# A change to a kernel

A Trainium2 kernel in raw Bass. Each change is traced through the code before it is run; then its result is given, and at the end why.

## The inputs

From the reference program:

~~~python
D_MODEL = 1024
BATCH = 1
SEQ = 256
DEPTH = 2
HEAD_DIM = 64
MIX_WIDTH = D_MODEL
N_HEADS_A = (MIX_WIDTH // 2) // (2 * HEAD_DIM)
DV_A = 2 * HEAD_DIM
N_HEADS_B = (MIX_WIDTH // 2) // HEAD_DIM
DILATED_PATTERNS = ((128, 1), (512, 4), (2048, 16))
N_HEADS_C = (MIX_WIDTH // 2) // HEAD_DIM
MOBA_BLOCK = 256
MOBA_TOPK = 3
MOBA_Q_CHUNK = 16
N_HEADS_D = (MIX_WIDTH // 2) // HEAD_DIM
FORGET_BIAS_INIT = 4.0
Q_BLOCK = 128
NUM_BUCKETS = 32
MAX_DISTANCE = 128
N_BIAS_HEADS = max(N_HEADS_A + N_HEADS_B, N_HEADS_C)
D_FF = -(-8 * D_MODEL // (3 * 256)) * 256
LN_EPS = 1e-5
DEEPNORM_ALPHA = (2 * DEPTH) ** 0.25
DEEPNORM_BETA = (8 * DEPTH) ** -0.25
ATTN_SCALE = HEAD_DIM ** -0.5
AB_SIZES = [N_HEADS_A * 2 * HEAD_DIM, N_HEADS_A * 2 * HEAD_DIM, N_HEADS_A * DV_A,
            N_HEADS_B * HEAD_DIM, N_HEADS_B * HEAD_DIM, N_HEADS_B * HEAD_DIM]
CD_SIZES = [N_HEADS_C * HEAD_DIM] * 3 + [N_HEADS_D * HEAD_DIM] * 3 + [N_HEADS_D]
IN_AB = sum(AB_SIZES)
def setup_inputs(seed=0):
    out = dict(first_inputs(seed))
    for name, value in second_inputs(seed + 1).items():
        if name != "x":
            out[name + "_2"] = value
    return out
def setup_inputs(seed=0):
    import zlib
    import numpy as np
    out = dict(_drawn_inputs(seed))
    spreads = {}
    factors = {'b_ada': 2.987,
     'diff_subln_g': 8.0,
     'forget_b': 24.696,
     'ssd_conv_b_2': 3.359,
     's5_a_re_2': 64.0,
     's5_b_re_2': 2.892,
     's5_b_im_2': 2.887,
     's5_c_re_2': 2.883,
     's5_c_im_2': 2.886,
     's5_b_glu_2': 8.0,
     'attn_q_norm_2': 8.0,
     'attn_k_norm_2': 8.0,
     'attn_rel_bias_2': 8.0,
     'pool_scale_2': 3.12}
    for name, (base, spread) in spreads.items():
        noise = np.random.default_rng([zlib.crc32(name.encode()), seed]).standard_normal(out[name].shape)
        drawn = base * np.exp(spread * noise) if base else spread * noise
        out[name] = jnp.asarray(drawn.astype(out[name].dtype))
    for name, factor in factors.items():
        out[name] = (out[name] * factor).astype(out[name].dtype)
    return out
~~~

## The kernel

This version passes the check below. Parts that the changes do not touch are left out, as marked.

~~~python
from contextlib import ExitStack
import numpy as np
import concourse.bass as bass
from concourse import mybir
F32 = mybir.dt.float32
F32R = mybir.dt.float32r
BF16 = mybir.dt.bfloat16
ACT = mybir.ActivationFunctionType
ALU = mybir.AluOpType
AX = mybir.AxisListType
P = 128
T = 256
TT = T // P
D = 1024
KC = D // P
# ... lines 16 to 19 left out
RING = 3
# ... lines 21 to 23 left out
NUM_BUCKETS, MAX_DISTANCE = 32, 128
# ... lines 25 to 29 left out
TOEP = 384
# ... lines 31 to 38 left out
TR = {n: i for i, n in enumerate(["ab", "o_ab", "ff0", "cd", "o_cd", "ff1", "f1a", "even", "o_even", "f2a", "f1b",
                                  "odd", "o_odd", "f2b"])}
SUMS = {n: i for i, n in enumerate(["o_ab", "ff0", "o_cd", "ff1", "f1a", "o_even", "f2a", "f1b", "o_odd", "f2b"])}
FFN = {n: i for i, n in enumerate(["ff0", "ff1", "f1a", "f2a", "f1b", "f2b"])}
# ... lines 43 to 48 left out
def constants():
# ... lines 50 to 56 left out
    onehot = ((bucket[None, :] == np.arange(NUM_BUCKETS)[:, None]) & (d >= 0)).astype(np.float32)
# ... lines 58 to 68 left out
def build_program(nc, a, out):
    ctx = ExitStack()
    with ctx:
# ... lines 72 to 75 left out
        bank = [ctx.enter_context(nc.psum_tensor(f"bank{i}", [P, 512], F32)) for i in range(8)]
# ... lines 77 to 81 left out
        hH = sb("hH", [P, KC, T], F32R)
        hL = sb("hL", [P, KC, T], F32R)
# ... lines 84 to 87 left out
        ident = sb("ident", [P, P])
# ... lines 89 to 102 left out
        lnS = sb("lnS", [P, 4, 16])
# ... lines 104 to 116 left out
        bias = carve(mix, 6144, 12, T)
# ... lines 118 to 120 left out
        tF = carve(mix, 1024, KC, T)
# ... lines 122 to 141 left out
        ada_out = [sem(f"ada_out{i}") for i in range(2)]
        nat_ready, tr_done, t32_ready, t32_odd, th_ready, tl_ready = (
            sem(s) for s in ("nat_ready", "tr_done", "t32_ready", "t32_odd", "th_ready", "tl_ready"))
        y_part, x_part = sem("y_part"), sem("x_part")
# ... lines 146 to 152 left out
        v_step, a_step, g_step = sem("v_step"), sem("a_step"), sem("g_step")
        setup_in, toep_out, toep_in, out_done = (sem(s) for s in ("setup_in", "toep_out", "toep_in", "out_done"))
        events = {}
        def ev(name):
            if name not in events:
                events[name] = sem("e_" + name)
            return events[name]
# ... lines 160 to 185 left out
        def toep_tile(row, heads):
            return bass.AP(toep, row * TOEP, [[1, P], [TOEP, heads], [1, T]])
# ... lines 188 to 195 left out
        def copies(name, p):
            return {"ab": p if p <= 4 else 2 * p - 4, "cd": 12 + 2 * p, "odd": 28 + 2 * p}[name]
        def shared_values(name, p):
# ... lines 199 to 205 stand in the diff
            return 7 if name == "f1a" and isinstance(i, int) and (i, tt) == (1, 0) else GU_BANK[tt]
# ... lines 207 to 213 stand in the diff
                     {s + 5 * i: [(0, 6 + i, *((0, 3), (3, 6), (6, 8))[s - 2])] for s in (2, 3, 4) for i in range(2)})
        ADA_TURN = ({3: (1, 2), 6: (0, 2), 8: (1, 3), 11: (0, 3), 13: (1, 4)}, {5: (0, 6), 10: (0, 7)})
        ADA_DONE = ({4: (1, 2), 7: (0, 2), 9: (1, 3), 12: (0, 3), 13: (1, 4)}, {6: (0, 6), 11: (0, 7)})
        ADA_LAST = (1, 5)
        BEFORE_RMS = ("f1a", "f2a", "f1b", "f2b")
        RMS = {n: i for i, n in enumerate(["f1a", "even", "f2a", "f1b", "odd", "f2b"])}
        RFFN = {n: i for i, n in enumerate(["f1a", "f2a", "f1b", "f2b"])}
# ... lines 221 to 225 left out
        mv = carve(small, 56, 2, 2)
        std = carve(small, 60, 2)
        rstd = carve(small, 62, 2)
# ... lines 229 to 242 left out
        SET = 6144
        rows = mix[0:NCOL, SET:SET + P]
        rowC = mix[0:48, SET + 128:SET + 256]
        onehot = mix[0:NUM_BUCKETS, SET + 256:SET + 640]
        addc = mix[0:20, SET + 640:SET + 1024]
        table = mix[0:NUM_BUCKETS, SET + 1024:SET + 1044]
# ... lines 249 to 295 left out
        for name in TR:
            TRD[name] = n_groups
            n_groups += {"o_ab": 2, "o_cd": 0, "o_even": 0, "o_odd": 0}.get(name, 4)
# ... lines 299 to 306 stand in the diff
        head_pick = aH[0:72, 1, 128:136]
        cumHL = aH[0:72, 0, :]
        cumH, cumL = cumHL[0:8], cumHL[64:72]
# ... lines 310 to 317 left out
        def even_pe(pe, mm, cols_unit, part, rows_half, rows_last, narrow, row_bc, keep_busy, turn_tile):
            n0, u0, o0 = START["even"], PROJ["even"], START["o_even"]
            def unit(u):
                pe.wait_ge(proj_evac, u0 + u + EVAC0 - 2)
                cols_unit((n0 + u) % RING, n0 + u, bank[4 + u % 3], "even" if u == 0 else None)
            def gate_units(lo, hi):
                for u in (6, 7):
                    first, end = max(lo - 16 * (u - 6), 0), min(hi - 16 * (u - 6), 16)
# ... lines 326 to 399 left out
            def out_half(u, tt):
                if tt == 0:
                    pe.wait_ge(tl_ready, 4 * TR["o_even"] + u + 1)
# ... lines 403 to 407 left out
            pe.wait_ge(t32_ready, T32["even"] + 2)
            pe.wait_ge(t32_odd, T32_ODD["even"] + 2)
# ... lines 410 to 415 left out
            pe.wait_ge(row_ready, ROW["even"] + 1)
# ... lines 417 to 489 left out
        def even_act(act_e, A, step, split_py, row_copy, upper_part):
# ... lines 491 to 493 left out
            def first_tap(k):
                act_e.wait_ge(proj_evac, u0 + k + 1 + EVAC0)
                for c in (2 * k, 2 * k + 1):
                    last = A(xbcT[:, c, :], xpad[:, c, 0:T], ACT.Identity, scale=cols[:, C_CONVW + c:C_CONVW + c + 1],
                             bias=cols[:, C_CONVB + c:C_CONVB + c + 1])
# ... lines 499 to 596 left out
        def even_dve(dve, step, split_py, lower_part):
            TTn, TS, STT = dve.tensor_tensor, dve.tensor_scalar, dve.scalar_tensor_tensor
# ... lines 599 to 766 left out
        def odd_pe(pe, mm, toks_unit, cols_unit, part, rows_half, row_bc, pair_scores, pair_turn, pair_values, turn_tile):
            n0, o0, G0, ready = START["odd"], START["o_odd"], PAIR0["odd"], 4 * TR["o_odd"]
# ... lines 769 to 844 left out
            turn_tile("f2b", 0)
            out_half(3, 1, (0,))
            out_half(3, 1, (1,))
        def odd_act(act_e, A, step, split_py, row_copy, pair_probs, pair_copy, pair_out, pair_direct):
# ... lines 849 to 882 left out
            for g, c in enumerate((2, 3, 6, 7)):
                last = A(t32[:, c, :], bank[6 + g // 2][:, (g % 2) * T:(g % 2) * T + T], ACT.Copy,
                         scale=cols[:, C_PSCALE + g:C_PSCALE + g + 1])
# ... lines 886 to 909 left out
        def odd_dve(dve, step, split_py, pair_maxima, pair_normalise, lower_parked, lower_direct):
            TTn, TS = dve.tensor_tensor, dve.tensor_scalar
            n0, o0, first = START["odd"], START["o_odd"], 4 * TR["o_odd"]
# ... lines 913 to 956 left out
            dve.wait_ge(th_ready, first + 1)
            TTn(aL[:], t32[:, 2:4, :], aH[:].bitcast(F32), ALU.subtract).then_inc(tl_ready, 1)
# ... lines 959 to 961 left out
            lower_parked(first + 1, 6, 2, 6).then_inc(tl_ready, 1)
            pair_normalise("odd", 2)
            lower_parked(first + 2, 0, 1, PARKED["odd"][0])
            lower_direct(1, 7).then_inc(tl_ready, 1)
            dve.wait_ge(tl_ready, first + 3)
            dve.sem_inc(o_done, 1)
# ... lines 968 to 974 left out
            dve.wait_ge(th_ready, first + 4)
            lower_direct(3, 7).then_inc(tl_ready, 1)
            dve.wait_ge(tl_ready, first + 4)
            dve.sem_inc(o_done, 1)
            dve.sem_inc(nat_ready, 2)
        POOL_WINDOWS = (2, 4, 8, 16)
        pooled = [pool_s[0][:, 0, :], pool_s[1][:, 1, :], pool_s[2][:, 2, :], pool_s[0][:, 3, :]]
        def pooling(pool, step):
# ... lines 983 to 990 left out
            for g, (w, z) in enumerate(zip(POOL_WINDOWS, pooled)):
                step(pool.tensor_scalar(z[:, 16:T], z[:, 16:T], 1.0 / w, None, ALU.mult))
                step(pool.tensor_tensor(z[:, 0:16], z[:, 0:16], poolc[:, 16 * g:16 * g + 16], ALU.mult))
                pool.tensor_tensor(z, z, uTo[:, g, :], ALU.subtract).then_inc(ev("pooled"), 1)
        block = ctx.enter_context(nc.Block())
        @block.sync
        def _(sp):
# ... lines 998 to 1040 left out
            sp.dma_start(ident[:], a["k_ident"]).then_inc(ev("first_in"), 16)
# ... lines 1042 to 1070 left out
        def _(pool):
# ... lines 1072 to 1088 left out
            load(onehot, a["k_onehot"], ev("table_in"))
            load(addc, a["k_add"], ev("table_in"))
            load(table[:, 0:12], a["rel_bias"], ev("table_in"))
            load(table[:, 12:20], a["rel_bias"][:, 0:8], ev("table_in"))
# ... lines 1093 to 1097 left out
            load(lower[:], a["k_lower"])
            load(upper[:], a["k_upper"])
            pool.wait_ge(ev("toep_rows"), 2)
# ... lines 1101 to 1107 stand in the diff
            pool.wait_ge(ev("first_sum"), 4)
            ada(0, 1, 3072, 16)
            pool.wait_ge(unit_used, USED0 + 3)
# ... lines 1111 to 1119 left out
            def load_ln(l, n):
                pool.dma_start(lnv[:, 0, :], a["ln_g"][l, n:n + 1, :].to_broadcast([P, D])).then_inc(ln_loaded, 16)
                pool.dma_start(lnv[:, 1, :], a["ln_b"][l, n:n + 1, :].to_broadcast([P, D])).then_inc(ln_loaded, 16)
            for l in range(2):
                pool.wait_ge(nat_ready, 2 * TR[("o_ab", "o_cd")[l]] + 2)
# ... lines 1125 to 1127 left out
                if l == 0:
                    pool.dma_start(bias[:, 0:8, :], toep_tile(12, 8)).then_inc(toep_in, 16)
# ... lines 1130 to 1156 left out
            pool.wait_ge(diag_ready, 2 * RMS["f1a"] + 2)
# ... lines 1158 to 1231 left out
            pool.wait_ge(nat_ready, 2 * TR["f2a"] + 2)
            pool.dma_start(bias[:, 0:8, :], toep_tile(20, 8)).then_inc(toep_in, 16)
            load(wpool, a["pool_w_2"][0].rearrange("g i o -> i g o"), ev("pool_in"))
            pool.wait_ge(toep_in, 48)
            pool.memset(bias[64:128, 0:8, 192:256], NEG).then_inc(ev("band_mask"), 1)
# ... lines 1237 to 1239 left out
        def _(act_e):
# ... lines 1241 to 1250 left out
            def ada_evac(slot, cnt, gdst=None, cdst=None, b=None):
                act_e.wait_ge(ada_mm[slot], cnt + 2)
                if gdst is not None:
                    A(gdst, bank[b or 7][:], ACT.Copy, bias=1.0).then_inc(ada_out[slot], 1)
                else:
                    A(cdst, bank[b or (0, 3)[slot]][:, 0:4], ACT.Copy).then_inc(ada_out[slot], 1)
            def upper_part(name, g):
# ... lines 1258 to 1261 left out
                A(hH[:, 2 * g:2 * g + 2, :], t32[:, 2 * g:2 * g + 2, :], ACT.Copy).then_inc(th_ready, 1)
# ... lines 1263 to 1291 left out
            def transposed(name, scale=None, offset=0.0, groups=4, direct=False):
                for g in range(groups):
                    if not direct:
                        if g % 2 == 0:
                            act_e.wait_ge(tr_done, TRD[name] + g + 2)
                            for c in (2 * g + 2, 2 * g + 3):
                                last = A(t32[:, c, :], bank[TURN_BANK[name][1 + g]][:, (c % 2) * T:(c % 2) * T + T], ACT.Identity,
                                         scale=scale(c), bias=offset(c) if offset else 0.0)
# ... lines 1300 to 1304 left out
                    for c in (2 * g, 2 * g + 1):
                        last = A(blocks(hH[:, c, :]), order(bank[TURN_BANK[name][g]][:, (c % 2) * T:(c % 2) * T + T]), ACT.Copy,
                                 scale=scale(c) if scale else 1.0)
                    last.then_inc(th_ready, 1)
            def mixer(name, o, l):
# ... lines 1310 to 1320 left out
                def upper_turned(g):
                    act_e.wait_ge(tr_done, TRD[o] + g + 1)
                    for c in (2 * g, 2 * g + 1):
                        last = A(blocks(hH[:, c, :] if g else aH[:, c, :]), backwards(bank[O_BANK[g]][:, (c % 2) * T:(c % 2) * T + T]), ACT.Copy,
                                 scale=cols[:, C_SUBLN:C_SUBLN + 1])
                    last.then_inc(th_ready, 1)
                def upper_parked(c, size, whole):
                    at = PARKED[name][c]
                    last = A(hH[:, c:c + size, :], t32[:, at:at + size, :], ACT.Copy)
                    if whole:
                        last.then_inc(th_ready, 1)
# ... lines 1332 to 1341 left out
                for s in range(STEPS):
# ... lines 1343 to 1358 left out
                    elif l == 1 and s == 2:
# ... lines 1360 to 1363 left out
                        A(F8[0], F8[0], ACT.Ln, bias=1.0).then_inc(ev("fd_ln"), 1)
# ... lines 1365 to 1373 left out
                    if l == 0 and s == 10:
                        act_e.wait_ge(ev("sub_part"), 1)
                        A(hstd[:, 0, 0:8], hstat[:, 0, 0:8], ACT.Sqrt, bias=eps_ln, scale=1.0 / P).then_inc(ev("sub_part"), 1)
# ... lines 1377 to 1391 left out
                pair_direct(name, 5, 5, 3).then_inc(th_ready, 1)
# ... lines 1393 to 1401 left out
                pair_direct(name, 7, 7, 3).then_inc(th_ready, 1)
                sqrt_table()
            def ffn(name, with_ada=False):
# ... lines 1405 to 1423 left out
                if name == "ff1":
                    A(s5c[:, 9, :], s5c[:, 8, :], ACT.Sin, scale=0.5).then_inc(ev("s5_sin"), 1)
# ... lines 1426 to 1500 left out
            def root(e, tt):
                act_e.wait_ge(var_ready, 2 * e + tt + 1)
                A(std[:, tt:tt + 1], mv[:, tt, 1:2], ACT.Sqrt, bias=eps_ln).then_inc(std_ready, 1)
# ... lines 1504 to 1516 stand in the diff
            def normed(name, e):
                if e != 3:
                    split_py(START[name] + 1)
# ... lines 1520 to 1522 left out
                if e == 0:
                    ada_evac(1, 5, cdst=adaC[:, 0, 28:32], b=2)
                    act_e.wait_ge(ev("joined"), 1)
# ... lines 1526 to 1538 left out
            def square(name, tt):
                if name == "f1a":
                    act_e.wait_ge(ev("x_done"), 7 + tt)
                else:
                    act_e.wait_ge(nat_ready, 2 * TR[name] + tt + 1)
                step(A(junk, x[:, tt, :], ACT.Square, scale=1.0 / 32.0, accum_out=xss[:, tt:tt + 1]))
                A(std[:, tt:tt + 1], xss[:, tt:tt + 1], ACT.Sqrt, bias=eps_rms).then_inc(ssq_ready, 1)
# ... lines 1546 to 1562 left out
            act_e.wait_ge(ev("consts"), 1)
# ... lines 1564 to 1584 left out
            def first_turned(h):
                act_e.wait_ge(ev("first_out"), 2 * h + 2)
                act_e.wait_ge(tr_done, 2 * h + 2)
                for c in (4 * h + 2, 4 * h + 3):
                    last = A(t32[:, c, :], bank[TURN_BANK["ab"][2 * h + 1]][:, (c % 2) * T:(c % 2) * T + T], ACT.Identity,
                             scale=adaC[:, 0, 8 + c:9 + c], bias=adaC[:, 0, c:c + 1])
# ... lines 1591 to 1606 left out
            for l, (p, o, f) in enumerate((("ab", "o_ab", "ff0"), ("cd", "o_cd", "ff1"))):
                joined = lambda at, e: (lambda c: lnS[:, e, at + c:at + c + 1])
# ... lines 1609 to 1614 left out
                if l == 0:
# ... lines 1616 to 1618 left out
                    A(adaC[:, 1, 16:32], bank[1][:, 0:16], ACT.Copy).then_inc(ada_out[1], 1)
# ... lines 1620 to 1641 left out
        def _(dve):
            step = Chain(dve, v_step)
            TTn, TS, STT = dve.tensor_tensor, dve.tensor_scalar, dve.scalar_tensor_tensor
            def split(slot, n):
# ... lines 1646 to 1648 left out
                TTn(wL[:, slot, :], raw[:, slot, :], wH[:, slot, :].bitcast(F32), ALU.subtract).then_inc(lo_ready, 1)
            def split_py(n):
                split(n % RING, n)
            def split_quarters(n):
                dve.wait_ge(hi_ready, n + 1)
                for half, done in enumerate((ev("lo_half"), lo_ready)):
                    at = slice(UNIT // 2 * half, UNIT // 2 * half + UNIT // 2)
                    TTn(wL[:, n % RING, at], raw[:, n % RING, at], wH[:, n % RING, at].bitcast(F32), ALU.subtract).then_inc(done, 1)
# ... lines 1657 to 1727 left out
            def pair_maxima(name, p, banks):
# ... lines 1729 to 1732 left out
                for m, (_, _, _, _, b, _) in enumerate(HEADS[name][2 * p:2 * p + 2]):
# ... lines 1734 to 1737 left out
                    for tt, (lo, hi, bb) in enumerate(((0, 128, b0), (128, 384, b1))):
                        last = dve.tensor_tensor_reduce(out=sW[:, m, lo:hi], in0=bank[banks[m]][:, lo:hi], in1=bb,
                                                        scale=-1.0, scalar=3.0e38, op0=ALU.add, op1=ALU.min,
# ... lines 1741 to 1760 left out
            def mixer(name, o, l):
                n0, G0 = START[name], PAIR0[name]
                def lower_turned(g):
                    dve.wait_ge(th_ready, 4 * TR[o] + g + 1)
# ... lines 1765 to 1768 left out
                    last.then_inc(tl_ready, 1)
# ... lines 1770 to 1772 left out
                def forget(s):
# ... lines 1774 to 1788 left out
                    elif s == 5:
                        dve.wait_ge(ev("forget_hi"), 1)
                        TTn(F8L[:, 0:128], F8[3][:, 0:128], F8H[:, 0:128].bitcast(F32), ALU.subtract)
                        TTn(F8L[:, 128:384], F8[3], F8H[:, 128:384].bitcast(F32), ALU.subtract).then_inc(ev("forget_lo"), 1)
# ... lines 1793 to 1831 left out
                if l == 1:
                    for g in range(2):
                        lower_parked(4 * TR[o] + g, 2 * g, 2, 2 * g).then_inc(tl_ready, 1)
                lower_parked(4 * TR[o] + 2, 4, 1, PARKED[name][4])
                lower_direct(5, 3).then_inc(tl_ready, 1)
                dve.wait_ge(tl_ready, 4 * TR[o] + 3)
                dve.sem_inc(o_done, 1)
# ... lines 1839 to 1849 left out
                dve.wait_ge(th_ready, 4 * TR[o] + 4)
                lower_direct(7, 3).then_inc(tl_ready, 1)
                if l == 0:
                    split_py(n0 + 16)
                dve.wait_ge(tl_ready, 4 * TR[o] + 4)
                dve.sem_inc(o_done, 1)
                dve.sem_inc(nat_ready, 2)
            def ffn(name, with_ada=False):
                n0, f = START[name], 11 * FFN[name]
                def product(i, tt):
                    dve.wait_ge(sil_done, i * 2 + (2 * f + tt + 1))
                    up = bank[gu_bank(name, i, tt)][:, UC:2 * UC]
                    if name in RFFN:
                        STT(act[:, tt, :], up, rstd[:, tt:tt + 1], sil[:, tt, :], ALU.mult, ALU.mult).then_inc(act_mul, 1)
                    else:
                        TTn(act[:, tt, :], up, sil[:, tt, :], ALU.mult).then_inc(act_mul, 1)
                def hidden(i, high, low):
                    dve.wait_ge(act_hi, i + (f + 1))
                    TTn(low, bank[ACT_BANK][:].rearrange("p (a t) -> p a t", a=2), high.bitcast(F32), ALU.subtract).then_inc(act_lo, 1)
# ... lines 1869 to 1916 left out
                if with_ada:
                    dve.wait_ge(ada_out[1], 11)
# ... lines 1919 to 1922 left out
                hidden(FC - 1, hH[:, 0:2, :], hL[:, 0:2, :])
                split_py(n0 + 33)
            def y_in(tt, h, name):
                if (tt, h) != (1, 1):
                    dve.wait_ge(y_part, 3 * SUMS[name] + 2 * tt + h + 1)
                else:
                    dve.wait_ge(unit_used, START[name] + (33 if name in FFN else 4) + USED0)
            def layer_norm(e, gate, y, first=None):
                def gated(tt, h):
                    y_in(tt, h, y)
                    at = slice(512 * h, 512 * h + 512)
                    return TTn(nat[:, tt, at], bank[SUM_BANK[y][2 * tt + h]][:], gate1[:, gate, at], ALU.mult)
# ... lines 1935 to 1941 stand in the diff
                        if tt == 0:
# ... lines 1943 to 1961 stand in the diff
            def gain(e, tt):
                if tt == 0:
                    dve.wait_ge(ln_loaded, 32 * (e + 1))
                dve.wait_ge(tr_done, TRD[LN_TR[e]] + (4 if LN_TR[e] == "cd" else 2 * tt + 2))
                step(TTn(x[:, tt, :], x[:, tt, :], lnv[:, 0, :], ALU.mult))
            def offset(e, tt):
                TTn(x[:, tt, :], x[:, tt, :], lnv[:, 1, :], ALU.add).then_inc(ev("x_done"), 1)
                if tt == 1:
                    dve.wait_ge(ev("x_done"), 2 * e + 2)
                    dve.sem_inc(ln_used, 1)
            def residual(y, last=False):
                for tt in range(TT):
                    for h in range(2):
# ... lines 1975 to 1977 left out
                        elif h == 1:
                            ins.then_inc(nat_ready, 1)
                        elif tt == 1:
                            ins.then_inc(x_part, 1)
# ... lines 1982 to 1985 left out
            def lower_piece(name, tt, half):
                c, t = slice(4 * half, 4 * half + 4), slice(tt * P, tt * P + P)
                dve.wait_ge(th_ready, 4 * TR[name] + 2 * tt + half + 1)
                TTn(hL[:, c, t], tF[:, c, t], hH[:, c, t].bitcast(F32), ALU.subtract).then_inc(tl_ready, 1)
            def rms_piece(name, tt, half, gain):
# ... lines 1991 to 1993 left out
                TTn(tF[:, c, t], bank[TURN_BANK[name][g]][:].rearrange("p (k t) -> p k t", k=4), by, ALU.mult).then_inc(t32_ready, 1)
            def rms_pieces(y, name, gain):
                residual_half(y, 0, 0)
                residual_half(y, 0, 1).then_inc(nat_ready, 1)
                rms_piece(name, 0, 0, gain)
                rms_piece(name, 0, 1, gain)
                residual_half(y, 1, 0).then_inc(x_part, 1)
                lower_piece(name, 0, 0)
                residual_half(y, 1, 1).then_inc(nat_ready, 1)
# ... lines 2003 to 2024 left out
            for s, k in ((lo_ready, LO0), (unit_used, USED0), (proj_evac, EVAC0), (nat_ready, 2), (ada_mm[0], 3),
                         (ada_mm[1], 3), (ada_out[0], 3), (ada_out[1], 3), (ada_step[0], 16), (ada_step[1], 16)):
                dve.sem_inc(s, k)
            dve.memset(rowR[:], 0.0).then_inc(ev("consts"), 1)
            dve.memset(zeros[:], 0.0).then_inc(ev("consts"), 1)
# ... lines 2030 to 2034 left out
            dve.memset(ada_b[:], 0.0).then_inc(ev("consts"), 1)
# ... lines 2036 to 2040 left out
            def first_turned(h):
                dve.wait_ge(ev("first_out"), 2 * h + 2)
                dve.wait_ge(tr_done, 2 * h + 1)
                for c in (4 * h, 4 * h + 1):
                    last = TS(t32[:, c, :], bank[TURN_BANK["ab"][2 * h]][:, (c % 2) * T:(c % 2) * T + T], adaC[:, 0, 8 + c:9 + c],
                              adaC[:, 0, c:c + 1], ALU.mult, ALU.add)
                last.then_inc(t32_ready, 1)
                lower_part(TR["ab"], 2 * h)
# ... lines 2049 to 2055 stand in the diff
            dve.tensor_copy(toepE[:, 128:383], relrow[:, 255:0:-1]).then_inc(ev("toep_rows"), 1)
            dve.tensor_tensor_reduce(out=lamrow[:, 0:64], in0=lamrow[:, 0:64], in1=lamrow[:, 64:128], scale=1.0,
                                     scalar=0.0, op0=ALU.mult, op1=ALU.add, accum_out=lam[0:1, 0:1])
            dve.tensor_tensor_reduce(out=lamrow[:, 128:192], in0=lamrow[:, 128:192], in1=lamrow[:, 192:256], scale=1.0,
                                     scalar=0.0, op0=ALU.mult, op1=ALU.add, accum_out=lam[0:1, 1:2]).then_inc(ev("lam_part"), 1)
            split_py(0)
            first_acc(1)
            first_turned(0)
# ... lines 2064 to 2076 stand in the diff
            TS(cols[:, C_SUBLN:C_SUBLN + 1], cols[:, C_SUBLN:C_SUBLN + 1], 1.0 - LAMBDA_INIT, None, ALU.mult)
            TS(cols[:, C_QN:C_QN + 1], cols[:, C_QN:C_QN + 1], ATTN_SCALE, None, ALU.mult).then_inc(ev("cols_ready"), 1)
            first_acc(3)
# ... lines 2080 to 2085 left out
            def s5_angle():
                dve.wait_ge(ev("s5_dt"), 1)
                step(TTn(th, dt, ai, ALU.mult))
                step(TS(t10, th, 1.0 / (2.0 * np.pi), ROUND_MAGIC, ALU.mult, ALU.add))
                step(TS(t10, t10, ROUND_MAGIC, None, ALU.subtract))
# ... lines 2091 to 2095 left out
                dve.sem_inc(ev("s5_angle"), 1)
# ... lines 2097 to 2115 left out
            def join(e, l, at):
                sh, sc = adaC[:, l, at:at + 8], adaC[:, l, at + 8:at + 16]
                step(TS(sc, sc, 1.0, None, ALU.add))
                step(TTn(lnS[:, e, 0:8], lnC[:, 8 * e:8 * e + 8], sc, ALU.mult))
                step(TTn(lnS[:, e, 8:16], lnC[:, 32 + 8 * e:40 + 8 * e], sc, ALU.mult))
                step(TTn(lnS[:, e, 8:16], lnS[:, e, 8:16], sh, ALU.add))
# ... lines 2122 to 2124 left out
            def normed(e, gate, y):
                name = LN_TR[e]
                if name == "cd":
# ... lines 2128 to 2134 left out
                    dve.wait_ge(ada_out[1], 12)
# ... lines 2136 to 2175 left out
        def _(pe):
# ... lines 2177 to 2186 left out
            def cols_unit(slot, n, dst, name=None):
                H, L = unit_in(slot, n)
                for ft, k in by_pairs() if name else by_halves():
                    if name and ft == 0 and k % 2 == 0:
                        pe.wait_ge(tl_ready, 4 * TR[name] + k // 2 + 1)
# ... lines 2192 to 2196 left out
            def toks_unit(slot, n, dst, name=None):
                H, L = unit_in(slot, n)
                for tt, k in by_pairs() if name else by_halves():
                    if name and tt == 0 and k % 2 == 0:
                        pe.wait_ge(tl_ready, 4 * TR[name] + k // 2 + 1)
# ... lines 2202 to 2206 left out
            def part(slot, n, dst, tokens, lo, hi, name=None):
# ... lines 2208 to 2210 left out
                for half, k in (by_pairs() if name else by_halves())[lo:hi]:
                    at, out_c = slice(half * P, half * P + P), slice(half * T, half * T + T)
                    if name and half == 0 and k % 2 == 0:
                        pe.wait_ge(tl_ready, 4 * TR[name] + k // 2 + 1)
# ... lines 2215 to 2238 left out
            def rows_last(n, first, second, name, after):
# ... lines 2240 to 2247 left out
                rows_half(a_slot, *first, 1, False, False, name, (1,)).then_inc(unit_used, 1)
                rows_half(b_slot, *second, 1, False, True, name, (1,)).then_inc(unit_used, 1)
            def ada(l, slot, cnt, gate, b=None):
                pe.wait_ge(ada_step[slot], cnt * 8 + 8)
                pe.wait_ge(ada_out[slot], cnt + 1)
# ... lines 2253 to 2260 left out
            def keep_busy(b, count):
                for _ in range(count):
                    mm(bank[b][:], zeros[:, 0:128], zeros[:, 128:640], start=True, stop=True, skip_group_check=True)
# ... lines 2264 to 2272 stand in the diff
                        b, at = k // 2, (k % 2) * T + tt * P
                    if tt and k == 4 and name in XPART:
                        pe.wait_ge(nat_ready, 2 * TR[name] + 2)
                    last = pe.transpose(bank[TURN_BANK[name][b]][:, at:at + P], x[:, tt, k * P:k * P + P], ident[:])
                    if k % 4 == 3 if name in FFN else tt and k % 2:
                        last.then_inc(tr_done, 1)
            def transposed(name):
                busy = BUSY[name] if name in BUSY else (0, 0)
                if name in ("ab", "cd"):
                    keep_busy(TURN_BANK[name][0], busy[0])
# ... lines 2283 to 2286 left out
                keep_busy(BUSY_BANK[name], busy[1])
                if name == "cd":
                    pe.wait_ge(ada_out[1], 12)
# ... lines 2290 to 2300 left out
            def split_ready(name):
                pe.wait_ge(tl_ready, 4 * TR[name] + 4)
# ... lines 2303 to 2352 left out
            def mixer(name, o, l):
                n0, u0, G0 = START[name], PROJ[name], PAIR0[name]
                def dense(lo, hi):
                    for u in range(12):
                        first, end = max(lo - 16 * u, 0), min(hi - 16 * u, 16)
# ... lines 2358 to 2383 left out
                def out_half(u, tt, sides=(0, 1)):
                    n = n0 + 12 + u
                    if tt == 0:
                        pe.wait_ge(tl_ready, 4 * TR[o] + u + 1)
                        pe.wait_ge(lo_ready, n + (LO0 + 1))
                    high, low = (aH, aL) if l == 0 and u == 0 else (hH, hL)
                    if (l, u, tt) == (0, 0, 0):
                        rows_half(n % RING, high, low, 0, 0, True, False, o, (0,))
                        pe.wait_ge(tl_ready, 4 * TR[o] + 2)
# ... lines 2393 to 2409 left out
                for s in range(STEPS):
# ... lines 2411 to 2424 left out
                    if l == 0 and s in (6, 8, 11):
                        pe.wait_ge(ada_out[0 if s == 8 else 1], 5 if s == 11 else 4)
# ... lines 2427 to 2430 left out
                if l == 0:
                    pe.wait_ge(ada_out[0], 5)
                evacuated(11)
                out_half(0, 1)
                if l == 0:
                    ada_turn(*ADA_TURN[l][13], 2)
                    pe.wait_ge(ada_out[1], 6)
# ... lines 2438 to 2447 left out
                out_half(3, 0)
                out_half(3, 1)
                if l == 0:
# ... lines 2451 to 2461 stand in the diff
                                      stop=(half == 1 and k == 3 and j == 2), skip_group_check=True)
                    if tt == 1:
                        last.then_inc(unit_used, 1)
                    elif half == 1:
                        last.then_inc(gu_ready, 1)
                def turn_act(i):
                    pe.wait_ge(act_mul, i * 2 + (2 * f + 2))
                    for tt in range(TT):
                        for ft in range(2):
                            last = pe.transpose(bank[ACT_BANK][:, ft * T + tt * P:ft * T + tt * P + P], act[:, tt, ft * P:ft * P + P], ident[:])
                    last.then_inc(act_tr, 1)
                def lower_half(slot, n, i, weights=None):
                    pe.wait_ge(lo_ready, n + (LO0 + 1))
                    pe.wait_ge(act_mul, i * 2 + (2 * f - 1))
                    half_unit(slot, 0, 0)
# ... lines 2477 to 2504 left out
                def body(i, first=False, weights=(None, None, None)):
                    n = i * 3 + (n0 - 1)
                    lower_half((n0 + 2) % RING, n, i, weights[0])
                    if first:
# ... lines 2509 to 2511 left out
                    rows_unit((n0 + 4) % RING, n + 2, aH, aL, 0, first)
# ... lines 2513 to 2515 left out
                def gate_rows(tt):
                    pe.wait_ge(ada_out[1], 11)
                    ada(0, 0, 4, True, 7)
# ... lines 2519 to 2530 stand in the diff
                else:
                    pe.wait_ge(lo_ready, n0 + (LO0 + 2))
                pe.wait_ge(tl_ready, ready + 2)
                half_unit((n0 + 1) % RING, 1, 0, n0 + (LO0 + 2))
                pe.wait_ge(tl_ready, ready + 3)
                half_unit(n0 % RING, 0, 1)
                pe.wait_ge(tl_ready, ready + 4)
                half_unit((n0 + 1) % RING, 1, 1)
                if name == "f1a":
                    tiles_apart()
                else:
                    body(1, first=True)
# ... lines 2543 to 2588 left out
                rows_half(b_slot, hH, hL, 0, 1, False, True, None, (1,)).then_inc(unit_used, 1)
# ... lines 2590 to 2607 left out
            def ada_late(b):
                pe.wait_ge(ada_step[1], b * 8 + 56)
                pe.wait_ge(ada_out[1], b + 7)
# ... lines 2611 to 2615 left out
            def first_sums(i, busy):
                for half in range(2):
# ... lines 2618 to 2623 left out
                    keep_busy(6, busy[half])
# ... lines 2625 to 2634 left out
            pe.transpose(bank[0][:, 0:8], rows_c, ident[0:8, 0:8]).then_inc(ev("c_cols"), 1)
            pe.wait_ge(ev("consts"), 2)
            keep_busy(6, 4)
            pe.wait_ge(ev("silc"), 1)
# ... lines 2639 to 2645 stand in the diff
            pe.wait_ge(ev("x_in"), 16)
            for tt in range(TT):
                for k in range(KC):
                    at = (k % 2) * T + tt * P
                    last = pe.transpose(bank[TURN_BANK["ab"][k // 2]][:, at:at + P], x[:, tt, k * P:k * P + P], ident[:])
                    if tt and k % 2:
                        last.then_inc(tr_done, 1)
            keep_busy(6, 12)
            first_sums(1, (8, 0))
            keep_busy(6, 3)
            first_cols(1)
            keep_busy(6, 10)
            first_half(0, 0)
# ... lines 2659 to 2668 stand in the diff
            keep_busy(6, 4)
            pe.wait_ge(ev("cols_ready"), 2)
            pe.wait_ge(ev("lam_part"), 3)
            mm(bank[2][:, 400:401], ones[0:1, :], lam[0:1, 5:6], start=True, stop=True).then_inc(ev("lam_part"), 1)
            keep_busy(6, 4)
            for l, (p, o, f) in enumerate((("ab", "o_ab", "ff0"), ("cd", "o_cd", "ff1"))):
# ... lines 2675 to 2678 left out
            for l, (f1, p, o, f2) in enumerate((("f1a", "even", "o_even", "f2a"), ("f1b", "odd", "o_odd", "f2b"))):
                ffn(f1, p)
                transposed(p)
                if l == 0:
                    even_pe(pe, mm, cols_unit, part, rows_half, rows_last, narrow, row_bc, keep_busy, turn_tile)
# ... lines 2684 to 2701 left out
~~~

## The check

Each version is built for the chip and then run in the instruction-level simulator with its race detector on. The run must end, and the outputs must be finite and agree with the reference within bounds. A version can fail by a data race, a semaphore race, a deadlock, NaN or inf, wrong values, a read of memory that it has not written, or a refusal by the build. The simulator fills memory that was never written with NaN and refuses most reads of bytes that still belong to an earlier tile. The race detector takes semaphore waits and drains, with what follows from them, as order. Queue order serves between TensorE's matmuls and transposes, except in the row-tile case below; on another engine it does not order a compute instruction's write after an earlier compute instruction's read, whatever the distance. It also counts as data races, when nothing orders them, two engines on one PSUM bank and 32-partition quadrant, reads included; two matmuls from different row tiles of one tiling mode into one bank and quadrant; and two Pool instructions in which different Q7 cores both read or both write the same 16 partitions, the cores being counted from each operand's start partition. A wait on an engine's compute instruction covers its earlier compute instructions. Most reads of SBUF or PSUM bytes last written under another tensor's name are refused, padding included.

## Change 1, to the kernel above

~~~diff
--- before.py
+++ after.py
@@ -199,7 +199,7 @@
             return name == "ab" and p < 4
         LEAD, STEPS = 36, 13
         PARKED = {"ab": {4: 2}, "cd": {p: p for p in range(5)}, "odd": {0: 0}}
-        TURN_BANK = {n: (0, 1, 2, 3) if n in ("ff0", "ff1") else (2, 3, 6, 7) if n == "f2a" else (4, 6, 5, 7) if n in FFN
+        TURN_BANK = {n: (0, 1, 2, 3) if n in ("ff0", "ff1") else (0, 1, 5, 7) if n == "f1a" else (2, 3, 6, 7) if n == "f2a" else (4, 6, 5, 7) if n in FFN
                      else (4, 5, 1, 7) if n == "ab" else (4, 5, 6, 7) for n in TR}
         GU_BANK, ACT_BANK = (4, 5), 6
         def gu_bank(name, i, tt):
@@ -207,7 +207,7 @@
         SUM_BANK = {n: (4, 5, 6, 7) if n in ("o_ab", "o_cd") else (0, 1, 4, 5) if n == "o_even" else (0, 1, 2, 3) for n in SUMS}
         O_BANK = (4, 5, 0, 1)
         BUSY = {"ff0": (5, 9), "cd": (2, 5), "ff1": (5, 9), "f1a": (2, 9), "even": (0, 6)}
-        BUSY_BANK = {n: 4 if n in ("ff0", "ff1") else 0 for n in TR}
+        BUSY_BANK = {n: 4 if n in ("ff0", "ff1", "f1a") else 0 for n in TR}
         ADA_STEPS = ({1: [(1, 2, 0, 4)], 2: [(1, 2, 4, 8)], 3: [(0, 2, 0, 3)], 4: [(0, 2, 3, 6)], 5: [(0, 2, 6, 8), (1, 3, 0, 1)],
                       6: [(1, 3, 1, 5)], 7: [(1, 3, 5, 8)], 8: [(0, 3, 0, 3)], 9: [(0, 3, 3, 6)], 10: [(0, 3, 6, 8)],
                       11: [(1, 4, 0, 4)], 14: [(1, 5, 0, 3)], 15: [(1, 5, 3, 6)], 16: [(1, 5, 6, 8)]},
@@ -299,8 +299,9 @@
         T32 = {"ab": 0, "cd": 2, "even": 4, "o_even": 6, "f2a": 10, "f1b": 14, "f2b": 18}
         T32_ODD = {"ab": 0, "ff0": 2, "cd": 6, "ff1": 8, "f1a": 12, "even": 16}
         NORMED = {"ff0": 0, "ff1": 1, "f1a": 2}
+        PAIR_PLACES = {"ff0": ("added_10", "stats_10"), "ff1": ("stats_10", "gated_11"), "f1a": ("gated_11", "added_11")}
         LN_TR = {0: "ff0", 1: "cd", 2: "ff1", 3: "f1a"}
-        XPART = {n: i for i, n in enumerate(["even", "f2a", "f1b", "odd", "f2b"])}
+        XPART = {n: i + len(NORMED) for i, n in enumerate(["even", "f2a", "f1b", "odd", "f2b"])}
         F8 = [late[0:8, 5632 + T * i:5632 + T * i + T] for i in range(4)]
         F8HL = aH[0:72].rearrange("p a t -> p (a t)")[:, 0:384]
         F8H, F8L = F8HL[0:8], F8HL[64:72]
@@ -1101,7 +1102,7 @@
             pool.dma_start(toep.ap()[0:20, :], toepA).then_inc(toep_out, 16)
             pool.dma_start(toep.ap()[20:28, :], toepE).then_inc(toep_out, 16)
             pool.wait_ge(toep_out, 32)
-            pool.wait_ge(ev("cols_tr"), 1)
+            pool.wait_ge(ev("setup_mm"), 2)
             pool.wait_ge(raw_full[2], 32)
             pool.dma_start(bias[:, 0:4, :], toep_tile(0, 4)).then_inc(toep_in, 16)
             pool.dma_start(bias[:, 4:12, :], toep_tile(4, 8)).then_inc(ev("toep_more"), 16)
@@ -1504,13 +1505,22 @@
             def normed_piece(name, e, tt, half):
                 g = 2 * tt + half
                 act_e.wait_ge(tr_done, TRD[name] + g + 1)
-                for k in range(4):
+                if g == 0:
+                    for c in range(2):
+                        last = A(tF[:, c, 0:P], bank[TURN_BANK[name][0]][:, c * P:c * P + P], ACT.Identity,
+                                 scale=lnS[:, e, c:c + 1], bias=lnS[:, e, 8 + c:9 + c])
+                    step(last)
+                    A(hH[:, 0:2, 0:P], tF[:, 0:2, 0:P], ACT.Copy).then_inc(ev("pair_hi"), 1)
+                for k in range(2 if g == 0 else 0, 4):
                     c = 4 * half + k
                     last = A(tF[:, c, tt * P:tt * P + P], bank[TURN_BANK[name][g]][:, k * P:k * P + P], ACT.Identity,
                              scale=lnS[:, e, c:c + 1], bias=lnS[:, e, 8 + c:9 + c])
                 last.then_inc(t32_odd, 1)
                 act_e.wait_ge(t32_odd, T32_ODD[name] + g + 1)
-                upper_piece(tt, half)
+                if g == 0:
+                    A(hH[:, 2:4, 0:P], tF[:, 2:4, 0:P], ACT.Copy).then_inc(th_ready, 1)
+                else:
+                    upper_piece(tt, half)
             def upper_piece(tt, half):
                 c, t = slice(4 * half, 4 * half + 4), slice(tt * P, tt * P + P)
                 A(hH[:, c, t], tF[:, c, t], ACT.Copy).then_inc(th_ready, 1)
@@ -1935,7 +1945,29 @@
                 def normalise(tt):
                     dve.wait_ge(std_ready, 2 * e + tt + 1)
                     step(dve.reciprocal(rstd[:, tt:tt + 1], std[:, tt:tt + 1]))
+                    if first and tt == 0:
+                        TS(x[:, 0, 0:512], x[:, 0, 0:512], mv[:, 0, 0:1], rstd[:, 0:1], ALU.subtract, ALU.mult).then_inc(x_part, 1)
+                        if e == 0:
+                            modulations_joined()
+                        TS(x[:, 0, 512:D], x[:, 0, 512:D], mv[:, 0, 0:1], rstd[:, 0:1], ALU.subtract, ALU.mult).then_inc(nat_ready, 1)
+                        return
                     TS(x[:, tt, :], x[:, tt, :], mv[:, tt, 0:1], rstd[:, tt:tt + 1], ALU.subtract, ALU.mult).then_inc(nat_ready, 1)
+                def modulations_joined():
+                    dve.wait_ge(ada_out[1], 7)
+                    join(0, 0, 16)
+                    dve.sem_inc(ev("joined"), 1)
+                def lower_pair(i):
+                    if i:
+                        dve.wait_ge(th_ready, 4 * TR[first] + 1)
+                    else:
+                        dve.wait_ge(ev("pair_hi"), NORMED[first] + 1)
+                    c = slice(2 * i, 2 * i + 2)
+                    TTn(hL[:, c, 0:P], tF[:, c, 0:P], hH[:, c, 0:P].bitcast(F32), ALU.subtract)\
+                        .then_inc(tl_ready if i else ev("pair_lo"), 1)
+                def pair_after(op):
+                    places = PAIR_PLACES.get(first)
+                    if op in places:
+                        lower_pair(places.index(op))
                 for tt in range(TT):
                     for h in range(2):
                         at = slice(512 * h, 512 * h + 512)
@@ -1943,19 +1975,19 @@
                             dve.wait_ge(ada_out[0], (4, 6, 8, 10)[e] + h)
                         step(gated(tt, h))
                         if first and (tt, h) == (1, 1):
-                            lower_piece(first, 0, 0)
+                            pair_after("gated_11")
                         step(STT(x[:, tt, at], x[:, tt, at], ALPHA, nat[:, tt, at], ALU.mult, ALU.add))
+                        if first and tt == 1:
+                            pair_after(f"added_1{h}")
                         last = dve.bn_stats(stat[:, tt, 6 * h:6 * h + 6], x[:, tt, at])
+                        if first and (tt, h) == (1, 0):
+                            pair_after("stats_10")
                     step(last)
                     dve.bn_aggr(mv[:, tt, :], stat[:, tt, 0:12].rearrange("p (h s) -> p h s", h=2)).then_inc(var_ready, 1)
                     if tt == 0:
                         normalise(0)
                     elif first:
                         lower_piece(first, 0, 1)
-                    if (e, tt) == (0, 0):
-                        dve.wait_ge(ada_out[1], 7)
-                        join(0, 0, 16)
-                        dve.sem_inc(ev("joined"), 1)
                 normalise(1)
                 if first:
                     split_quarters(START[first] + 1)
@@ -2049,7 +2081,7 @@
                 lower_part(TR["ab"], 2 * h + 1)
             dve.wait_ge(ev("first_b"), 32)
             first_acc(0)
-            dve.wait_ge(ev("toep_mm"), 1)
+            dve.wait_ge(ev("setup_mm"), 1)
             TTn(toepA, bank[1][0:20, 0:TOEP], addc, ALU.add).then_inc(ev("toep_rows"), 1)
             dve.tensor_copy(toepE[:, 0:128], relrow[:, 256:257].to_broadcast([8, 128]))
             step(dve.memset(toepE[:, 383:384], 0.0))
@@ -2064,13 +2096,13 @@
             dve.wait_ge(setup_in, 16 * SETUP_LOADS)
             dve.wait_ge(ev("rows_in"), 16 * ROW_LOADS)
             dve.tensor_copy(rowC[32:48, :].rearrange("n (g p) -> n g p", g=2), dt2.unsqueeze(2).to_broadcast([16, 2, HD]))\
-                .then_inc(ev("dt_rows"), 1)
+                .then_inc(ev("consts"), 1)
             split_py(1)
             first_acc(2)
             dve.wait_ge(ev("lam_part"), 2)
             step(TTn(lam[0:1, 4:5], lam[0:1, 3:4], lam[0:1, 2:3], ALU.subtract))
             TS(lam[0:1, 5:6], lam[0:1, 4:5], -LAMBDA_INIT, None, ALU.add).then_inc(ev("lam_part"), 1)
-            dve.wait_ge(ev("cols_tr"), 1)
+            dve.wait_ge(ev("setup_mm"), 2)
             dve.tensor_copy(lnC[:], bank[2][:, 176:240])
             dve.tensor_copy(colC[:], bank[2][:, 128:176]).then_inc(ev("cols_ready"), 1)
             step(dve.tensor_copy(cols[:], bank[2][:, 0:NCOL]))
@@ -2264,9 +2296,13 @@
             def turn_tile(name, tt):
                 if tt and name in XPART:
                     pe.wait_ge(x_part, XPART[name] + 1)
+                elif tt == 0 and name in NORMED:
+                    pe.wait_ge(x_part, NORMED[name] + 1)
                 else:
                     pe.wait_ge(nat_ready, 2 * TR[name] + tt + 1)
                 for k in range(KC):
+                    if tt == 0 and k == 4 and name in NORMED:
+                        pe.wait_ge(nat_ready, 2 * TR[name] + 1)
                     if name in FFN:
                         b, at = 2 * tt + k // 4, (k % 4) * P
                     else:
@@ -2451,11 +2487,13 @@
                     ada_turn(*ADA_LAST, 2)
             def ffn(name, after=None, with_ada=False):
                 n0, f, ready = START[name], 11 * FFN[name], 4 * TR[name]
-                def half_unit(slot, half, tt, lo_second=None, i=0):
+                def half_unit(slot, half, tt, lo_second=None, i=0, pair_second=None):
                     H, L = (w[:, slot, :].rearrange("p (k c) -> p k c", k=4) for w in (wH, wL))
                     for k in range(4):
                         if k == 2 and lo_second:
                             pe.wait_ge(lo_ready, lo_second)
+                        if k == 2 and pair_second:
+                            pe.wait_ge(tl_ready, pair_second)
                         c, t = 4 * half + k, slice(tt * P, tt * P + P)
                         for j, (h, w) in enumerate(((hH[:, c, t], H), (hH[:, c, t], L), (hL[:, c, t], H))):
                             last = mm(bank[gu_bank(name, i, tt)][:], h, w[:, k, :], start=(half == 0 and k == 0 and j == 0),
@@ -2519,12 +2557,16 @@
                 def late(b):
                     return lambda tt: tt == 1 and ada_late(b)
                 if name not in XPART:
-                    keep_busy(TURN_BANK[name][0], BUSY[name][0])
+                    keep_busy(BUSY_BANK[name], BUSY[name][0])
                     turn_tile(name, 0)
                     keep_busy(BUSY_BANK[name], BUSY[name][1])
                 pe.wait_ge(lo_ready, n0 + (LO0 + 1))
-                pe.wait_ge(tl_ready, ready + 1)
-                half_unit(n0 % RING, 0, 0)
+                if name in NORMED:
+                    pe.wait_ge(ev("pair_lo"), NORMED[name] + 1)
+                    half_unit(n0 % RING, 0, 0, pair_second=ready + 1)
+                else:
+                    pe.wait_ge(tl_ready, ready + 1)
+                    half_unit(n0 % RING, 0, 0)
                 turn_tile(name, 1)
                 if name in NORMED:
                     pe.wait_ge(ev("lo_half"), NORMED[name] + 1)
@@ -2639,7 +2681,7 @@
             first_sums(0, (4, 0))
             pe.wait_ge(ev("consts"), 3)
             pe.wait_ge(ev("table_in"), 16 * 6)
-            mm(bank[1][0:20, 0:TOEP], table, onehot, start=True, stop=True).then_inc(ev("toep_mm"), 1)
+            mm(bank[1][0:20, 0:TOEP], table, onehot, start=True, stop=True).then_inc(ev("setup_mm"), 1)
             pe.wait_ge(ev("silc"), 2)
             first_cols(0)
             pe.wait_ge(ev("toep_rows"), 1)
@@ -2659,10 +2701,10 @@
             first_sums(2, (0, 0))
             first_half(1, 0)
             pe.wait_ge(ev("rows_in"), 16 * ROW_LOADS)
-            pe.wait_ge(ev("dt_rows"), 1)
+            pe.wait_ge(ev("consts"), 4)
             pe.transpose(bank[2][:, 0:NCOL], rows, ident[0:NCOL, 0:NCOL])
             pe.transpose(bank[2][:, 176:240], rowL, ident[0:64, 0:64])
-            pe.transpose(bank[2][:, 128:176], rowC, ident[0:48, 0:48]).then_inc(ev("cols_tr"), 1)
+            pe.transpose(bank[2][:, 128:176], rowC, ident[0:48, 0:48]).then_inc(ev("setup_mm"), 1)
             first_sums(3, (4, 0))
             first_cols(2)
             first_cols(3)
~~~

### Trace

1. Hunks in order.
 - `TURN_BANK["f1a"]` goes from (4,6,5,7) to (0,1,5,7).
 - `BUSY_BANK["f1a"]` goes from 0 to 4; ff0 and ff1 stay at 4.
 - `PAIR_PLACES` is new, and `XPART` indices shift by 3 (semaphore x_part).
 - Pool waits on setup_mm at 2 in place of cols_tr.
 - ACT `normed_piece`: piece 0 is split into chunks 0-1 and 2-3, with new semaphore pair_hi and buffers tF, hH.
 - DVE `layer_norm`: the tile 0 normalise is split into column halves (x_part, nat_ready), the join moves between them, and lower_pair uses pair_lo and tl_ready on hL.
 - DVE and PE: toep_mm and cols_tr become setup_mm, and dt_rows becomes the fourth consts count.
 - PE `turn_tile`: x_part wait first, nat_ready at k=4.
 - PE `half_unit`: gains pair_second.
 - PE `ffn`: the first keep_busy moves from `TURN_BANK[name][0]` to `BUSY_BANK[name]`, and the pair_lo wait is added.

2. f1a turn banks. Its layer norm has e=3 and y=ff1, so `SUM_BANK` is (0,1,2,3). DVE reads banks 0 and 1 in gated(0,0) and gated(0,1), both before normalise(0). PE writes bank 0 only after `pe.wait_ge(x_part, NORMED[name] + 1)`, which follows those reads on DVE. A wait on an engine's compute instruction covers its earlier compute instructions, so banks 0 and 1 are free. Banks 5 and 7 are as before for tile 1, and both lie outside (0,1,2,3).

3. f1a filler. Both keep_busy calls now write bank 4. The ff1 sums lie in 0..3, and the old first call already wrote bank 4 here. The second call sits between transposes into banks 0, 1 and a start=True matmul into bank 4, all on one PE queue. It is harmless.

4. x_part counts. The calls with `first` have ff0, ff1, f1a as target, giving values 1, 2, 3. Then "even" is incremented from 3 to 4, and turn_tile("even",1) waits `XPART+1` = 3+0+1 = 4. The last, f2b, has XPART 7 and waits 8. All printed increments are DVE's, in program order. The counts agree.

5. nat_ready in the split tile. normalise(0) increments it once, in the second half, so totals are unchanged. turn_tile(name,0) reads x[:,0,0:512] for k=0..3 after x_part and x[:,0,512:1024] for k=4..7 after `nat_ready, 2*TR+1`. For k=0..3 the destination is TURN_BANK[0], for k=4..7 TURN_BANK[1], and tr_done rises at k=3 and k=7. Each half is written before it is read.

6. Can the join inside normalise deadlock for e=0? DVE waits ada_out[1] at 7, which ACT gives by `ada_evac(1, 5, ..., b=2)` after ada_mm from PE. PE issues `ada_turn(*ADA_LAST, 2)` at the end of mixer, before ffn. It does not depend on nat_ready at k=4, so no cycle shows in the printed lines.

7. ACT piece 0. It writes tF chunks 0 and 1, steps, copies them to hH and raises pair_hi by one per norm: 1, 2, 3. The loop then does k=2,3 and raises t32_odd once; the copy of chunks 2-3 raises th_ready once. Other pieces run k=0..3 as before. Totals of t32_odd and th_ready are unchanged.

8. DVE lower_pair. ff0: pair 0 at added_10, pair 1 at stats_10. ff1: stats_10, gated_11. f1a: gated_11, added_11. Each pair is done once, pair 0 first, and both precede `lower_piece(first, 0, 1)`. pair_lo waits are NORMED+1 = 1, 2, 3; tl_ready still rises once for the piece. In half_unit, k=0,1 use chunks 0,1 after pair_lo, and k=2 waits tl_ready at ready+1. hH visibility follows from DVE's wait on pair_hi or th_ready. These operands are ordered.

9. setup_mm: PE increments it at the bias-table matmul (1) and at the row transpose (2); DVE waits 1 then 2, Pool waits 2. consts: the printed DVE memsets are rowR, zeros, ada_b, giving 3, then rowC gives 4. Lines 2030-2034 are left out, so a further increment there cannot be excluded, but PE's older wait at 3 fits the three printed ones.

10. First filler for ff0 and ff1. The changed line is `keep_busy(BUSY_BANK[name], BUSY[name][0])`. Before, ff0 gave bank `TURN_BANK["ff0"][0]` = 0, five times. Now it gives bank 4, five times, and ff1 likewise. What does bank 4 hold then? `SUM_BANK` for o_ab and o_cd is (4,5,6,7), so bank 4 is the (tt=0, h=0) output sum. DVE reads it in `TTn(nat[:, tt, at], bank[SUM_BANK[y][2 * tt + h]][:], gate1...)` after `y_part` reaches 3*SUMS+1.

11. Does a PE wait cover that read before the filler? In ffn the filler precedes turn_tile, whose x_part wait is the first that follows the DVE reads. Before ffn, PE runs `out_half(3, 0)` and `out_half(3, 1)`. For l=1 the ada_turn is skipped, since it stands under `if l == 0`. out_half's visible waits are tl_ready and lo_ready at tt=0. DVE raised tl_ready to 4*TR[o]+4 before entering the layer norm, so that wait precedes gated(0,0). The rest of out_half is left out, but it produces the sums DVE is waiting for. For l=0, ada_turn concerns ADA_LAST, whose inputs precede the norm; layer_norm's printed body raises nothing PE waits on before var_ready and x_part.

12. So matmuls with start=True write all 128 partitions of bank 4 while VectorE may be reading it, with no semaphore from that read to the write. y_part orders the sum before the read, not the read before the overwrite. The Trainium skill's page "PSUM — Partial Sum Buffer" says TensorE writing and VectorE reading one bank and quadrant together is a collision the hardware does not arbitrate. Depending on timing, the filler may also replace the sum by zeros before DVE reads it. The old first filler in bank 0 was clear of these sums; the second, in bank 4, comes after turn_tile's wait, and thus after gated(0,0).

13. Weighing. The semaphore merges, x_part shift, split pieces and f1a banks close. The filler in bank 4 is unordered against gated(0,0) for ff0 and again for ff1, on every schedule as far as semaphores go. The first fault met should be a PSUM race in the first layer norm after o_ab; wrong values are only its possible consequence.

Verdict before the run: it fails with a data race (chance of passing: 5 in 100).

### Result

The version failed with a data race.

~~~text
PsumBankConflict: PSUM bank conflict (core 0): PE WRITE(bank4) and the earlier DVE READ(bank4) both use PSUM bank 4, partitions 0-31, and nothing orders them: the earlier instruction is DVE instruction #216 and engine PE is only synchronized with DVE instructions through #214.
Prior Instruction I-3151 : DVE TensorTensor wait:S[y_part]>=1 out=[dt.float32@s_t32_set:[[2048, 128], [1, 512]]] in=[dt.float32@bank4_set:[[512, 128], [1, 512]], dt.float32@s_gate1_set:[[2048, 128], [1, 512]]] op=AluOpType.mult  update:S[v_step]++1
Current Instruction I-5888 :  PE Matmult out=[dt.float32@bank4_set:[[512, 128], [1, 512]]] in=[dt.bfloat16@s_zeros_set+128:[[640, 128], [1, 512]], dt.bfloat16@s_zeros_set:[[640, 128], [1, 128]]] start_tensor_calc=True stop_tensor_calc=True tile_size=(128, 128) tile_position=(0, 0) 
~~~

## Trying a fix

Steps 10 to 12 found this fault. The message's DVE instruction #216, which waits for y_part at 1, is gated(0, 0) reading bank 4; the zeros matmul is ff0's first filler, while PE knows DVE only through #214. The repair needs a bank clear of the preceding sums: 0 for ff0 and ff1, 4 for f1a.

~~~diff
--- before.py
+++ after.py
@@ -2558,5 +2558,5 @@
                     return lambda tt: tt == 1 and ada_late(b)
                 if name not in XPART:
-                    keep_busy(BUSY_BANK[name], BUSY[name][0])
+                    keep_busy(4 if name == "f1a" else TURN_BANK[name][0], BUSY[name][0])
                     turn_tile(name, 0)
                     keep_busy(BUSY_BANK[name], BUSY[name][1])
~~~

The first fillers of ff0 and ff1 return to bank 0, outside the o_ab and o_cd sums in 4 to 7; f1a keeps bank 4, outside the ff1 sums in 0 to 3. The second fillers follow the x_part wait and stay in bank 4. No count changes. The remaining risk is a fault in the split pieces or the new f1a turn banks that this race hid, since parts of the ACT and PE order are left out. Chance of passing: 88 in 100.

The patched version passed the check.

The run confirms that the reported conflict is gone and that the split pieces, merged semaphores and new f1a turn banks pass together; none of these hunks was tested alone, and the patched version was not run on a chip. The patch cures the fault without adding a wait. It gives up the move to bank 4 only for the first fillers of ff0 and ff1; the same line mends both, and no other printed place needs it.

## Why change 1 failed

The rule that decides is the check's: two engines on one PSUM bank and quadrant need an order between them, reads included. It comes from the stated check. Before the change the first filler's bank lay outside the preceding sums, so no wait was needed.

A chip could be harmed (not run): the Trainium skill's "PSUM — Partial Sum Buffer" says such an overlap raises `PSUM_COLLISION` and can give wrong reads.

The trace in hindsight. The verdict was right, by the real cause. Steps 10 to 12 decided it, and they hold. Recounted: five fillers before "ff0", a first `y_part` wait of 1 there, `x_part` waits of 4 for "even" and 8 for "f2b". Step 11 leaned on the left-out part of `out_half`; the message settles that no wait there reaches the read. Steps 6 and 9 also passed over left-out lines; the patched version keeps both changes and passes, which settles them for the check. The same fault before "ff1", whose first wait is `y_part` 7, is likely but not named by the message; the patch removes it too.

To carry over. When a PE filler matmul changes bank, list which tensor lives in that bank at that point for every name that shares the line, and find the PE wait that follows its last reader; a wait issued after the filler does not protect it.
